# A change to a kernel

A Trainium2 kernel in Tile. Each change is traced through the code before it is run; then its result is given, and at the end why.

## The inputs

From the reference program:

~~~python
D_MODEL = 1024
BATCH = 1
SEQ = 512
DEPTH = 2
HEAD_DIM = 64
H_A = 8
KV_RANK = 128
H_IDX = 8
D_IDX = 64
TOPK_MAX = 256
H_B = 8
Q_BLOCK = 128
N_BUCKETS = 32
T5_MAX_DIST = 128
G_C = 8
CHUNK = 128
C_WIDTH = G_C * HEAD_DIM
G_D = 8
D_WIDTH = G_D * HEAD_DIM
CONV_W = 3
D_FF = 2816
N_EVEN = (DEPTH + 1) // 2
N_ODD = DEPTH // 2
ALPHA = (2.0 * DEPTH) ** 0.25
BETA = (8.0 * DEPTH) ** -0.25
LN_EPS = 1e-5
EVEN_WIDTHS = (H_A * HEAD_DIM, KV_RANK, H_IDX * D_IDX, D_IDX, H_IDX,
               H_B * HEAD_DIM, H_B * HEAD_DIM, H_B * HEAD_DIM, H_B)
ODD_WIDTHS = (C_WIDTH, C_WIDTH, D_WIDTH, D_WIDTH, D_WIDTH)
EVEN_PROJ = sum(EVEN_WIDTHS)
ODD_PROJ = sum(ODD_WIDTHS)
EVEN_MIX = H_A * HEAD_DIM + H_B * HEAD_DIM
ODD_MIX = C_WIDTH + D_WIDTH
kernel_name = "hybrid_dsa_fox_gmlp_shortconv_trunk"
_drawn_inputs = setup_inputs
def setup_inputs(seed: int = 0) -> dict:
    key = jax.random.key(seed)
    ks = jax.random.split(key, 18)
    def nrm(k, shape, scale):
        return jax.random.normal(k, shape, jnp.float32) * scale
    return {
        "x": nrm(ks[0], (BATCH, SEQ, D_MODEL), 1.0),
        "ln_g": 1.0 + nrm(ks[1], (DEPTH, 2, D_MODEL), 0.02),
        "ln_b": nrm(ks[2], (DEPTH, 2, D_MODEL), 0.02),
        "rel_bias": nrm(ks[3], (N_BUCKETS, H_A), 0.5),
        "ev_w_in": nrm(ks[4], (N_EVEN, D_MODEL, EVEN_PROJ), D_MODEL ** -0.5),
        "ev_w_uk": nrm(ks[5], (N_EVEN, H_A, KV_RANK, HEAD_DIM), KV_RANK ** -0.5),
        "ev_w_uv": nrm(ks[6], (N_EVEN, H_A, KV_RANK, HEAD_DIM), KV_RANK ** -0.5),
        "ev_b_f": jax.random.uniform(ks[7], (N_EVEN, H_B), jnp.float32, 1.0, 4.0),
        "ev_w_o": nrm(ks[8], (N_EVEN, EVEN_MIX, D_MODEL), BETA * EVEN_MIX ** -0.5),
        "od_w_in": nrm(ks[9], (N_ODD, D_MODEL, ODD_PROJ), D_MODEL ** -0.5),
        "od_sgu_g": 1.0 + nrm(ks[10], (N_ODD, G_C, HEAD_DIM), 0.02),
        "od_sgu_w": nrm(ks[11], (N_ODD, G_C, CHUNK, CHUNK), CHUNK ** -0.5),
        "od_sgu_b": 1.0 + nrm(ks[12], (N_ODD, G_C, CHUNK), 0.1),
        "od_conv_w": nrm(ks[13], (N_ODD, CONV_W, D_WIDTH), CONV_W ** -0.5),
        "od_w_o": nrm(ks[14], (N_ODD, ODD_MIX, D_MODEL), BETA * ODD_MIX ** -0.5),
        "ffn_w_up": nrm(ks[15], (DEPTH, D_MODEL, 2 * D_FF), D_MODEL ** -0.5),
        "ffn_conv_w": nrm(ks[16], (DEPTH, CONV_W, 2 * D_FF), CONV_W ** -0.5),
        "ffn_w_down": nrm(ks[17], (DEPTH, D_FF, D_MODEL), BETA * D_FF ** -0.5),
    }
def setup_inputs(seed=0):
    import zlib
    import numpy as np
    out = dict(_drawn_inputs(seed))
    spreads = {}
    factors = {'rel_bias': 3.304, 'od_sgu_g': 8.0, 'od_sgu_b': 3.646}
    for name, (base, spread) in spreads.items():
        noise = np.random.default_rng([zlib.crc32(name.encode()), seed]).standard_normal(out[name].shape)
        drawn = base * np.exp(spread * noise) if base else spread * noise
        out[name] = __import__('jax').numpy.asarray(drawn.astype(out[name].dtype))
    for name, factor in factors.items():
        out[name] = (out[name] * factor).astype(out[name].dtype)
    return out
~~~

## The kernel

This version passes the check below.

~~~python
import math
from contextlib import ExitStack
import numpy as np
import concourse.bass as bass
import concourse.tile as tile
from concourse import mybir
F32 = mybir.dt.float32
FR = mybir.dt.float32r
AF = mybir.ActivationFunctionType
ALU = mybir.AluOpType
PSUM = bass.MemoryType.PSUM
AFTER = mybir.DependencyInfo(mybir.DependencyClass.NoSync, mybir.DependencyReason.DATA)
S = 512
D = 1024
NCH = 4
HD = 64
NH = 8
TOPK = 128
FF = 2816
NFF = FF // 128
ALPHA = float(4.0 ** 0.25)
EPS = 1e-5
BIG = 1e30
TAIL = 4
SEQ = "L4BT2SDV3"
POOL_CUT = tuple(range(12, 23)) + (97, 98, 99)
S1, S2, S3, S4 = 4, 3, 1, 2
WARM, WARM2 = 7, 5
def _f(ap):
    return ap.bitcast(F32)
dve = [None]
class Stream:
    def __init__(self, nc, src, raw, parts, ahead):
        self.nc, self.src, self.raw, self.parts = nc, src, raw, parts
        self.n = src.shape[0]
        self.ahead = ahead
        self.got = {}
        self.pending = {}
        self.loaded = 0
        self.split_to = 0
        self.hooks = {}
        self.big = {}
        self.on_pool = ()
    def load_to(self, n):
        while self.loaded < min(n, self.n):
            t = self.raw.tile([128, 1024], F32, name="raw")
            self.nc.sync.dma_start(t, self.src[self.loaded])
            self.pending[self.loaded] = t
            self.loaded += 1
    def _split(self, i):
        nc = self.nc
        self.load_to(i + 1)
        t = self.pending.pop(i)
        if i in self.hooks:
            self.hooks.pop(i)(t)
        if i in self.big:
            q = self.big.pop(i)()
            hi, lo = (q[:, 2 * j:2 * j + 2].rearrange("p a b -> p (a b)") for j in range(2))
        else:
            hi = self.parts.tile([128, 1024], FR, name="whi")
            lo = self.parts.tile([128, 1024], FR, name="wlo")
        nc.scalar.copy(hi, t)
        if i in self.on_pool:
            nc.gpsimd.tensor_tensor(out=lo, in0=t, in1=_f(hi), op=ALU.subtract)
        else:
            dve[0] = nc.vector.tensor_tensor(out=lo, in0=t, in1=_f(hi), op=ALU.subtract)
        self.got[i] = (hi, lo)
    def ready(self, n):
        while self.split_to < min(n, self.n):
            self._split(self.split_to)
            self.split_to += 1
    def get(self, i):
        while self.split_to < min(i + 1 + self.ahead, self.n):
            self._split(self.split_to)
            self.split_to += 1
        return self.got.pop(i)
def _body(ctx, tc, A):
    nc = tc.nc
    E = ctx.enter_context
    cst = E(tc.tile_pool(name="cst", bufs=1))
    quads = E(tc.tile_pool(name="quads", bufs=13))
    rawp = E(tc.tile_pool(name="rawp", bufs=3))
    wp = E(tc.tile_pool(name="wp", bufs=3))
    tmp = E(tc.tile_pool(name="tmp", bufs=8))
    sm = E(tc.tile_pool(name="sm", bufs=4))
    dr = E(tc.tile_pool(name="dr", bufs=1, space=bass.MemoryType.DRAM))
    ps5 = E(tc.tile_pool(name="ps5", bufs=5, space=PSUM))
    ps3 = ExitStack()
    tri = ps3.enter_context(tc.tile_pool(name="tri", bufs=1, space=PSUM))
    more = []
    turnus = [0]
    def bank():
        turnus[0] += 1
        pool = more[0] if more and turnus[0] % 8 >= 5 else ps5
        return pool.tile([128, 512], F32, name="bank")
    def temp():
        return tmp.tile([128, 512], F32, name="temp")
    def quad(dt=FR):
        return quads.tile([128, 4, 512], dt, name="quad")
    ws = Stream(nc, A["ws"], rawp, wp, 2)
    ws.on_pool = POOL_CUT
    base = [0]
    def unit():
        i = base[0]
        base[0] += 1
        return ws.get(i)
    FIRST = 2
    misc = quad()
    xq = [[quad(), quad()], [quad(), quad()]]
    nc.vector.memset(_f(misc[:, 0]), 0.0)
    w0 = [(rawp.tile([128, 1024], F32, name="raw"), wp.tile([128, 1024], FR, name="whi"),
           wp.tile([128, 1024], FR, name="wlo")) for _ in range(FIRST)]
    def load_w(u, hf):
        c = slice(hf * 512, hf * 512 + 512)
        raw, hi, lo = (t[:, c] for t in w0[u])
        nc.sync.dma_start(raw, A["ws"][u][:, c])
        nc.scalar.copy(hi, raw)
        nc.vector.tensor_tensor(out=lo, in0=raw, in1=_f(hi), op=ALU.subtract)
    def load_x(k):
        r = temp()
        nc.sync.dma_start(r, A["xT"][:, k])
        hi, lo = xq[0][k // 4][:, k % 4], xq[1][k // 4][:, k % 4]
        nc.scalar.copy(hi, r)
        nc.vector.tensor_tensor(out=lo, in0=r, in1=_f(hi), op=ALU.subtract)
    load_w(0, 0)
    load_x(0)
    load_w(1, 0)
    for k in (1, 2, 3):
        load_x(k)
    load_w(0, 1)
    load_x(4)
    load_w(1, 1)
    for k in (5, 6, 7):
        load_x(k)
    ws.loaded = ws.split_to = base[0] = FIRST
    ident = cst.tile([128, 128], F32)
    nc.gpsimd.memset(ident, 1.0)
    nc.gpsimd.affine_select(out=ident, in_=ident, pattern=[[-1, 128]], compare_op=ALU.is_equal,
                            fill=0.0, base=0, channel_multiplier=1)
    mhalf = cst.tile([128, 1], F32)
    nc.vector.memset(mhalf, -0.5)
    mhalf8 = cst.tile([128, 8], F32)
    nc.vector.memset(mhalf8, -0.5)
    bf = cst.tile([128, 1], F32)
    nc.gpsimd.dma_start(bf[64:72], A["b_f"])
    def mm3(out, a, b, first, last):
        nc.tensor.matmul(out, a[0], b[0], start=first, stop=False)
        nc.tensor.matmul(out, a[0], b[1], start=False, stop=False)
        return nc.tensor.matmul(out, a[1], b[0], start=False, stop=last)
    def mms(out, a, b, first, last):
        for i, (u, v) in enumerate(((a[0], b[0]), (a[0], b[1]), (a[1], b[0]))):
            nc.tensor.matmul(out, u, v, start=first and i == 0, stop=last and i == 2)
            yield
    def both(*runs):
        runs = list(runs)
        while runs:
            for r in list(runs):
                if next(r, "end") == "end":
                    runs.remove(r)
    def xk(xt, k, a=0, b=S):
        return xt[0][k // 4][:, k % 4, a:b], xt[1][k // 4][:, k % 4, a:b]
    def wk(w, a, b):
        return w[0][:, a:b], w[1][:, a:b]
    def half(w, xt, p, a, b):
        for k in range(8):
            m = mm3(p[:, a:b], wk(w, k * 128, k * 128 + 128), xk(xt, k, a, b), k == 0, k == 7)
        return m
    def proj(w, xt):
        p = bank()
        half(w, xt, p, 0, S)
        return p
    def proj_steps(w, xt, p):
        for k in range(8):
            yield from mms(p, wk(w, k * 128, k * 128 + 128), xk(xt, k), k == 0, k == 7)
    last_mm = [None]
    def proj_t(us, xt, n):
        p = bank()
        for k in range(8):
            o = (k % 2) * 512
            last_mm[0] = mm3(p, xk(xt, k, n * 128, n * 128 + 128), wk(us[k // 2], o, o + 512), k == 0, k == 7)
        return p
    def cut2(hi, lo, p, scale=1.0):
        if scale == 1.0:
            nc.scalar.copy(hi, p)
            dve[0] = nc.vector.tensor_tensor(out=lo, in0=p, in1=_f(hi), op=ALU.subtract)
        else:
            nc.scalar.mul(hi, p, scale)
            dve[0] = nc.vector.scalar_tensor_tensor(out=lo, in0=p, scalar=scale, in1=_f(hi),
                                           op0=ALU.mult, op1=ALU.subtract)
    def load_gb(l, i):
        q = quad(F32)
        for s, src in enumerate((A["ln_g"], A["ln_b"])):
            nc.gpsimd.dma_start(q[:, 2 * s:2 * s + 2].rearrange("p a b -> p (a b)"),
                                src[l, i].partition_broadcast(128))
        return [q[:, j] for j in range(4)]
    def load_res(src, n):
        r = []
        for hf in range(2):
            t = temp()
            nc.gpsimd.dma_start(t, src[n * 128:n * 128 + 128, hf * 512:hf * 512 + 512])
            r.append(t)
        return r
    def ln_chunk(n, ph, res, gb, dst):
        st = sm.tile([128, 2, 6], F32, name="st")
        mv = sm.tile([128, 2], F32, name="mv")
        ve = sm.tile([128, 1], F32, name="ve")
        rs = sm.tile([128, 1], F32, name="rs")
        for hf in range(2):
            nc.vector.scalar_tensor_tensor(out=res[hf], in0=res[hf], scalar=ALPHA, in1=ph[hf],
                                           op0=ALU.mult, op1=ALU.add)
            nc.vector.bn_stats(st[:, hf], res[hf])
        nc.vector.bn_aggr(mv, st)
        nc.vector.tensor_scalar(ve, mv[:, 1:2], EPS, None, op0=ALU.add)
        nc.gpsimd.tensor_tensor(out=rs, in0=ve, in1=mhalf, op=ALU.pow)
        for hf in range(2):
            r = res[hf]
            nc.vector.scalar_tensor_tensor(out=r, in0=r, scalar=mv[:, 0:1], in1=gb[hf],
                                           op0=ALU.subtract, op1=ALU.mult)
            if n < NCH - 1:
                nc.scalar.mul(r, r, rs)
                nc.gpsimd.tensor_tensor(out=r, in0=r, in1=gb[2 + hf], op=ALU.add)
            else:
                nc.vector.scalar_tensor_tensor(out=r, in0=r, scalar=rs, in1=gb[2 + hf],
                                               op0=ALU.mult, op1=ALU.add)
            nc.sync.dma_start(dst[n * 128:n * 128 + 128, hf * 512:hf * 512 + 512], r)
    def ln_turn(n, res, xt, after):
        for hf in range(2):
            r = res[hf]
            p = bank()
            for j in range(4):
                t = nc.tensor.transpose(p[:, j * 128:j * 128 + 128], r[:, j * 128:j * 128 + 128], ident)
                if j == 0 and after is not None:
                    tc.add_manual_dep(t.ins, after.ins.name, AFTER, reason="behind the products that hide the norm")
            c = slice(n * 128, n * 128 + 128)
            cut2(xt[0][hf][:, :, c], xt[1][hf][:, :, c], p.rearrange("p (a b) -> p a b", a=4))
    def out_ln(lhs, nk, res_src, l, i, dst, nbig, last=False, begun=None):
        head = nk - TAIL
        if begun is None:
            pb = [[None, None] for _ in range(NCH)]
            for hf in range(2):
                for n in range(NCH):
                    pb[n][hf] = bank()
            for k in range(head, nk + (0 if last else nbig)):
                ws.big[base[0] + k] = quad
            for k in range(head):
                w = unit()
                for hf in range(2):
                    for n in range(NCH):
                        mm3(pb[n][hf], lhs(k, n), wk(w, hf * 512, hf * 512 + 512), k == 0, False)
        else:
            pb, run = begun
        us = [unit() for _ in range(TAIL)]
        gb = load_gb(l, i)
        xt = None if last else [[quad(), quad()], [quad(), quad()]]
        rs = []
        for n in range(NCH):
            rs.append(load_res(res_src, n))
            while begun is not None and pb[min(n + 1, NCH - 1)][1] is None and next(run, "end") != "end":
                pass
            for hf in range(2):
                for k in range(head, nk):
                    m = mm3(pb[n][hf], lhs(k, n), wk(us[k - head], hf * 512, hf * 512 + 512),
                            k == 0, k == nk - 1)
                if not last and hf == 0 and n >= 2:
                    ln_turn(n - 2, rs[n - 2], xt, m)
            ln_chunk(n, pb[n], rs[n], gb, dst)
            if not last:
                ws.ready(base[0] + n + 1)
        late = None if last else [lambda m, n=n: ln_turn(n, rs[n], xt, m) for n in (2, 3)]
        return xt, late
    def ffn(l, xt, late, res_src, dst, last):
        cw = fcw[l]
        with tc.tile_pool(name=f"ffx{l}", bufs=2) as fx:
            hq = []
            def conv(p, j):
                t = temp()
                nc.scalar.mul(t, p, cw[:, j, 2:3])
                nc.vector.scalar_tensor_tensor(out=t[:, 1:], in0=p[:, :S - 1], scalar=cw[:, j, 1:2], in1=t[:, 1:],
                                               op0=ALU.mult, op1=ALU.add)
                nc.vector.scalar_tensor_tensor(out=t[:, 2:], in0=p[:, :S - 2], scalar=cw[:, j, 0:1], in1=t[:, 2:],
                                               op0=ALU.mult, op1=ALU.add)
                return t
            for i in range(NFF):
                if i % 2 == 0:
                    hq.append(quad() if len(hq) < 9 else fx.tile([128, 4, 512], FR, name="quadx"))
                q = hq[-1]
                if i < 2:
                    if i == 0:
                        first = []
                        for j in range(4):
                            w = unit()
                            p = bank()
                            m = half(w, xt, p, 0, 256)
                            first.append((w, p))
                            if j % 2 == 1:
                                late[j // 2](m)
                        for w, p in first:
                            half(w, xt, p, 256, 512)
                    pg, pv = first[2 * i][1], first[2 * i + 1][1]
                else:
                    pg = proj(unit(), xt)
                    pv = proj(unit(), xt)
                tg = conv(pg, i)
                nc.scalar.activation(tg, tg, AF.Silu)
                tv = conv(pv, NFF + i)
                nc.vector.tensor_tensor(out=tv, in0=tg, in1=tv, op=ALU.mult)
                hi, lo = q[:, i % 2], q[:, 2 + i % 2]
                nc.scalar.copy(hi, tv)
                nc.vector.tensor_tensor(out=lo, in0=tv, in1=_f(hi), op=ALU.subtract)
            def lhs(k, n):
                c = slice(n * 128, n * 128 + 128)
                return hq[k // 2][:, k % 2, c], hq[k // 2][:, 2 + k % 2, c]
            return out_ln(lhs, NFF, res_src, l, 1, dst, 4, last)
    x1 = dr.tile([S, D], F32, name="x1")
    x2 = dr.tile([S, D], F32, name="x2")
    x3 = dr.tile([S, D], F32, name="x3")
    with ExitStack() as m0:
        M = m0.enter_context
        mc = M(tc.tile_pool(name="mc", bufs=1))
        dp = M(tc.tile_pool(name="dp", bufs=3))
        ptp = M(tc.tile_pool(name="ptp", bufs=2))
        OFF = [0, 128, 384, 768]
        oh = temp()
        nc.gpsimd.dma_start(oh[:32], A["onehot"])
        rb = mc.tile([32, NH], F32)
        nc.gpsimd.dma_start(rb, A["rel_bias"])
        q = bank()
        for _ in range(WARM):
            nc.tensor.matmul(q, misc[:, 0, :128], misc[:, 0], start=True, stop=True)
        p0 = [bank() for _ in range(FIRST)]
        for k in range(8):
            for u in range(FIRST):
                a = 128 if u else 0
                w = w0[u][1:]
                mm3(p0[u][:, a:], wk(w, k * 128, k * 128 + 128), xk(xq, k, a), k == 0, k == 7)
                if k == 0 and u == 0:
                    for _ in range(WARM2):
                        nc.tensor.matmul(q, misc[:, 0, :128], misc[:, 0], start=True, stop=True)
            if k == 6:
                p = bank()
                nc.tensor.matmul(p[:NH, :384], rb, oh[:32, :384], start=True, stop=True)
                t = temp()
                nc.vector.tensor_scalar(t[:NH, :384], p[:NH, :384], -1.0, None, op0=ALU.mult)
                tb_d = dr.tile([NH, 384], F32, name="tb_d")
                nc.gpsimd.dma_start(tb_d, t[:NH, :384])
                p = bank()
                nc.tensor.matmul(p[:, :NH], oh[:32, 384:512], rb, start=True, stop=True)
                far = mc.tile([128, NH], F32)
                nc.vector.tensor_scalar(far, p[:, :NH], -1.0, None, op0=ALU.mult)
        p = p0[0]
        cw = temp()
        nc.scalar.copy(cw, p)
        nc.scalar.copy(misc[0:64, 0], p[0:64])
        nc.vector.tensor_tensor(out=misc[0:64, 1], in0=p[0:64], in1=_f(misc[0:64, 0]), op=ALU.subtract)
        nc.scalar.copy(misc[64:128, 0], _f(misc[0:64, 0]))
        nc.vector.tensor_copy(misc[64:128, 1], _f(misc[0:64, 1]))
        z = temp()
        e = temp()
        one = temp()
        g = slice(64, 72)
        nc.scalar.activation(z[g], cw[g], AF.Identity, bias=bf[g])
        nc.vector.scalar_tensor_tensor(out=e[g], in0=z[g], scalar=-1.0, in1=z[g], op0=ALU.mult, op1=ALU.max)
        nc.scalar.activation(e[g], e[g], AF.Exp, scale=-1.0)
        nc.scalar.activation(e[g], e[g], AF.Ln, bias=1.0)
        nc.vector.scalar_tensor_tensor(out=z[g], in0=z[g], scalar=0.0, in1=e[g], op0=ALU.min, op1=ALU.subtract)
        nc.gpsimd.memset(one[g], 1.0)
        nc.vector.tensor_tensor_scan(out=cw[g], data0=one[g], data1=z[g], initial=0.0, op0=ALU.mult, op1=ALU.add)
        fk_d = dr.tile([NH, S], F32, name="fk_d")
        nc.gpsimd.dma_start(fk_d, cw[g])
        for k in range(8, 12):
            ws.big[k] = quad
        qi = [quad(), quad()]
        lt = slice(128, S)
        for m in range(4):
            if m < FIRST - 1:
                p = p0[1 + m]
            else:
                p = bank()
                half(unit(), xq, p, 128, S)
            for s, (a, b) in enumerate(((slice(0, 64), slice(64, 128)), (slice(64, 128), slice(0, 64)))):
                nc.scalar.mul(qi[s][a, m, lt], p[a, lt], float(HD ** -0.5))
                nc.vector.scalar_tensor_tensor(out=qi[s][b, m, lt], in0=p[a, lt], scalar=float(HD ** -0.5),
                                               in1=_f(qi[s][a, m, lt]), op0=ALU.mult, op1=ALU.subtract)
        p = proj(unit(), xq)
        cut2(misc[:, 2], misc[:, 3], p)
        c_hi, c_lo = misc[:, 2], misc[:, 3]
        p = bank()
        for n in range(NCH):
            nc.tensor.transpose(p[:, n * 128:n * 128 + 128], cw[:, n * 128:n * 128 + 128], ident)
        p3 = p.rearrange("p (a b) -> p a b", a=4)
        nfq = mc.tile([128, NCH, NH], F32)
        nc.scalar.mul(nfq, p3[:, :, 64:72], -1.0)
        wi = mc.tile([128, NCH, NH], F32)
        nc.scalar.mul(wi, p3[:, :, 96:104], float(NH ** -0.5))
        sel = [None] + [mc.tile([128, 128 * (j + 1)], F32, name=f"sel{j}") for j in (1, 2, 3)]
        def scores(j):
            n = 128 * (j + 1)
            for h in range(NH):
                c = slice(j * 128, j * 128 + 128)
                p = bank()
                for s in range(2):
                    nc.tensor.matmul(p[:, :n], qi[h % 2][:, h // 2, c], misc[:, s, :n], start=s == 0, stop=s == 1)
                t = temp()
                nc.scalar.activation(t[:, :n], p[:, :n], AF.Relu)
                s = wi[:, j, h:h + 1]
                if h == 0:
                    nc.vector.tensor_scalar(sel[j], t[:, :n], s, None, op0=ALU.mult)
                else:
                    nc.vector.scalar_tensor_tensor(out=sel[j], in0=t[:, :n], scalar=s, in1=sel[j],
                                                   op0=ALU.mult, op1=ALU.add)
            nc.gpsimd.affine_select(out=sel[j][:, n - 128:], in_=sel[j][:, n - 128:], pattern=[[-1, 128]],
                                    compare_op=ALU.is_ge, fill=-3e38, base=0, channel_multiplier=1)
        def choose():
            for j in (1, 2, 3):
                n = 128 * (j + 1)
                wk2 = temp()
                src = sel[j]
                for r in range(TOPK // 8):
                    m8 = sm.tile([128, 8], F32, name="m8")
                    m = nc.vector.max(out=m8, in_=src)
                    tc.add_manual_dep(m.ins, dve[0].ins.name, AFTER, reason="rounds keep pace with the products")
                    nc.vector.match_replace(out=wk2[:, :n], in_to_replace=m8, in_values=src, imm_value=-3.4e38)
                    src = wk2[:, :n]
                    yield
                nc.vector.tensor_tensor(out=sel[j], in0=wk2[:, :n], in1=sel[j], op=ALU.is_equal)
                nc.gpsimd.tensor_scalar(sel[j], sel[j], BIG, 0.0, op0=ALU.mult, op1=ALU.add)
        made = {}
        finished = set()
        bg = iter(())
        def step(n=1):
            for _ in range(n):
                next(bg, None)
        def pair_b(i):
            q = made[i] = quad()
            if i >= 1:
                ws.big[base[0] + 3] = quad
            for s, scale in ((0, -float(HD ** -0.5)), (2, 1.0)):
                w = unit()
                p = bank()
                for _ in proj_steps(w, xq, p):
                    yield
                cut2(q[:, s], q[:, s + 1], p, scale)
                if i < 2:
                    step(S2)
                yield
            finished.add(i)
        pair0 = pair_b(0)
        for _ in range(25):
            next(pair0)
        for j in (1, 2, 3):
            scores(j)
        tp_d = dr.tile([NH, 128, 384], F32, name="tp_d")
        nc.gpsimd.dma_start(tp_d, tb_d[:, None, :].to_broadcast([NH, 128, 384]))
        T5 = mc.tile([128, NH, 256], F32)
        nc.gpsimd.dma_start(T5, bass.AP(tensor=tp_d.tensor, offset=tp_d.offset + 127,
                                      ap=[[383, 128], [128 * 384, NH], [1, 256]]))
        nc.gpsimd.affine_select(out=T5[:, :, 128:], in_=T5[:, :, 128:], pattern=[[0, NH], [-1, 128]],
                                compare_op=ALU.is_ge, fill=BIG, base=0, channel_multiplier=1)
        bg = choose()
        for _ in pair0:
            pass
        us = [unit() for _ in range(4)]
        vB = [quad(), quad()]
        for n in range(NCH):
            p = proj_t(us, xq, n)
            cut2(vB[0][:, n], vB[1][:, n], p)
            step(S1)
        ukv = []
        vA = []
        def pair_a(i):
            if i == 0:
                step(100)
            if i == 0:
                ukv.append(unit())
                vA.extend([quad(), quad()])
                for n in range(NCH):
                    p = bank()
                    c = slice(n * 128, n * 128 + 128)
                    mm3(p, (c_hi[:, c], c_lo[:, c]), wk(ukv[0], 512, 1024), True, True)
                    cut2(vA[0][:, n], vA[1][:, n], p)
                    yield
            q = made[4 + i] = quad()
            p = bank()
            mm3(p, wk(ukv[0], i * 128, i * 128 + 128), (c_hi, c_lo), True, True)
            cut2(q[:, 2], q[:, 3], p)
            yield
            w = unit()
            p = bank()
            yield from proj_steps(w, xq, p)
            cut2(q[:, 0], q[:, 1], p, -float(HD ** -0.5))
            finished.add(4 + i)
        fks = []
        def load_fk(h):
            if h < NH:
                fks.append(temp())
                nc.sync.dma_start(fks[-1], fk_d[h].partition_broadcast(128))
        load_fk(0)
        load_fk(1)
        def bias_b(h):
            d = dp.tile([128, 1280], F32, name="d")
            fk = fks.pop(0)
            for j in range(NCH):
                n = 128 * (j + 1)
                o = OFF[j]
                nc.gpsimd.tensor_scalar(d[:, o:o + n], fk[:, :n], 1.0, nfq[:, j, h:h + 1],
                                        op0=ALU.mult, op1=ALU.add)
                nc.gpsimd.affine_select(out=d[:, o + n - 128:o + n], in_=d[:, o + n - 128:o + n],
                                        pattern=[[-1, 128]], compare_op=ALU.is_ge, fill=BIG, base=0,
                                        channel_multiplier=1)
            load_fk(h + 2)
            return d
        def bias_a(h):
            d = dp.tile([128, 1280], F32, name="d")
            nc.gpsimd.tensor_copy(d[:, :128], T5[:, h, 128:])
            for j in (1, 2, 3):
                n = 128 * (j + 1)
                o = OFF[j]
                nc.gpsimd.tensor_tensor(out=d[:, o + n - 256:o + n], in0=sel[j][:, n - 256:], in1=T5[:, h],
                                        op=ALU.add)
                if j > 1:
                    nc.gpsimd.tensor_scalar(d[:, o:o + n - 256], sel[j][:, :n - 256], 1.0, far[:, h:h + 1],
                                            op0=ALU.mult, op1=ALU.add)
            return d
        oq = []
        def dslice(d, j):
            return d[:, OFF[j]:OFF[j] + 128 * (j + 1)]
        st_ = {}
        biases = {}
        def bias(h):
            if h < 16:
                biases[h] = (bias_b if h < 8 else bias_a)(h % 8)
        def logits(h):
            q = made[h // 2]
            d = biases.pop(h)
            r = slice(64 * (h % 2), 64 * (h % 2) + 64)
            b01, b2, b3 = bank(), bank(), bank()
            lg = [b01[:, :128], b01[:, 128:384], b2[:, :384], b3]
            def run(j):
                n = 128 * (j + 1)
                c = slice(j * 128, j * 128 + 128)
                return mms(lg[j], (q[r, 0, c], q[r, 1, c]), (q[r, 2, :n], q[r, 3, :n]), True, True)
            both(run(0), run(2))
            both(run(1), run(3))
            st_[h] = (d, lg)
        rd_d = dr.tile([8, 2 * NCH, 128], F32, name="rd_d")
        rds = {}
        def soft(h):
            d, lg = st_[h]
            mn = sm.tile([128, 4], F32, name="mn")
            den = sm.tile([128, 4], F32, name="den")
            for j in range(NCH):
                dj = dslice(d, j)
                dve[0] = nc.vector.tensor_tensor_reduce(out=dj, in0=lg[j], in1=dj, scale=1.0, scalar=3e38,
                                               op0=ALU.add, op1=ALU.min, accum_out=mn[:, j:j + 1])
                nc.scalar.activation(dj, dj, AF.Exp, bias=mn[:, j:j + 1], scale=-1.0, accum_out=den[:, j:j + 1])
            st_[h] = (d, den)
        def soft2(h):
            d, den = st_[h]
            if h % 2 == 0:
                rds[h // 2] = sm.tile([128, 8], F32, name="rd")
            o = 4 * (h % 2)
            nc.vector.reciprocal(rds[h // 2][:, o:o + 4], den)
        PO = [0, 512, 896, 1152]
        def turn(h):
            d = st_[h][0]
            p = tri.tile([128, 1536], F32, name="tri")
            for i in range(NCH):
                for j in range(i, NCH):
                    o = PO[i] + (j - i) * 128
                    nc.tensor.transpose(p[:, o:o + 128], d[:, OFF[j] + i * 128:OFF[j] + i * 128 + 128], ident)
                    fill(1)
            if h % 2 == 1:
                nc.tensor.transpose(p[:8, 1280:1408], rds.pop(h // 2), ident)
                row = temp()[:8, :128]
                nc.scalar.copy(row, p[:8, 1280:1408])
                nc.scalar.dma_start(rd_d[h // 2], row)
            pt = ptp.tile([128, 2, 1280], FR, name="pt")
            cut2(pt[:, 0], pt[:, 1], p[:, :1280])
            st_[h] = pt
        oq = []
        ot = {}
        def values(h):
            pt = st_.pop(h)
            if h % 4 == 0:
                oq.append(quad())
            i = h // 2
            v = vB if h < 8 else vA
            b0 = 64 * (h % 2)
            r = slice(b0, b0 + 64)
            p = bank()
            m = b0 + 64
            hv = h % 8
            if h % 2 == 0:
                ot[i] = [temp()]
            t = ot[i][0]
            def run(k):
                f = slice(64 * hv - b0, 64 * hv + 64)
                c = slice(PO[k], PO[k] + 512 - 128 * k)
                return mms(p[:m, k * 128:], (v[0][:, k, f], v[1][:, k, f]), (pt[:, 0, c], pt[:, 1, c]),
                           k == 0, k == 2)
            both(run(0), run(3))
            both(run(1))
            both(run(2))
            nc.scalar.copy(t[r], p[r])
            if h % 2 == 1:
                rb = temp()
                for e in range(2):
                    nc.sync.dma_start(rb[64 * e:64 * e + 64], rd_d[i, 4 * e:4 * e + 4].rearrange(
                        "a b -> (a b)").partition_broadcast(64))
                ot[i].append(rb)
        def divide(i):
            t, rb = ot.pop(i)
            q = oq[i // 2]
            o = (q[:, i % 2], q[:, 2 + i % 2])
            eng = nc.gpsimd if i < 4 else nc.vector
            eng.tensor_tensor(out=t, in0=t, in1=rb, op=ALU.mult)
            nc.scalar.copy(o[0], t)
            eng.tensor_tensor(out=o[1], in0=t, in1=_f(o[0]), op=ALU.subtract)
        def work():
            for i in range(2, 4):
                yield from pair_b(i)
            for i in range(4):
                yield from pair_a(i)
        def lhs(k, n):
            c = slice(n * 128, n * 128 + 128)
            return oq[k // 2][:, k % 2, c], oq[k // 2][:, 2 + k % 2, c]
        pb = [[None, None] for _ in range(NCH)]
        def begin():
            us = [unit() for _ in range(4)]
            for n in range(NCH):
                for hf in range(2):
                    p = bank()
                    for k in range(4):
                        yield from mms(p, lhs(k, n), wk(us[k], hf * 512, hf * 512 + 512), k == 0, False)
                    pb[n][hf] = p
        begun = begin()
        for k in range(26, 33):
            ws.big[k] = quad
        for _ in pair_b(1):
            pass
        todo = work()
        def fill(n):
            for _ in range(n):
                next(todo, None)
        bias(0)
        for h in range(20):
            for c in SEQ:
                if c == "L" and h < 16:
                    while h // 2 not in finished and next(todo, "end") != "end":
                        pass
                    logits(h)
                    if h == 15:
                        for _ in todo:
                            pass
                        todo = begun
                elif c == "B":
                    bias(h + 1)
                elif c == "D" and h >= 4 and h % 2 == 0:
                    divide(h // 2 - 2)
                elif c == "S" and h < 16:
                    soft(h)
                    step(S3)
                    soft2(h)
                    step(S4)
                elif c == "T" and 1 <= h <= 16:
                    turn(h - 1)
                elif c == "V" and 2 <= h <= 17:
                    values(h - 2)
                elif c.isdigit():
                    fill(int(c))
        ps3.close()
        more.append(ps3.enter_context(tc.tile_pool(name="ps3", bufs=3, space=PSUM)))
        fcw = [None, None]
        for l in range(2):
            fcw[l] = cst.tile([128, 2 * NFF, 3], F32, name=f"fcw{l}")
            nc.gpsimd.dma_start(fcw[l], A["fcw"][l])
        xt, late = out_ln(lhs, 8, A["x"], 0, 0, x1, 2, begun=(pb, begun))
    xt, late = ffn(0, xt, late, x1, x2, False)
    with ExitStack() as m1:
        M = m1.enter_context
        mc = M(tc.tile_pool(name="mc1", bufs=1))
        vp = M(tc.tile_pool(name="vp", bufs=2))
        sg = mc.tile([128, 512], F32)
        nc.gpsimd.dma_start(sg, A["sgu_g"].partition_broadcast(128))
        sb = mc.tile([128, NH], F32)
        nc.gpsimd.dma_start(sb, A["sgu_b"])
        ocw = mc.tile([128, 4, 3], F32)
        nc.gpsimd.dma_start(ocw, A["ocw"])
        def mask_w(t):
            nc.gpsimd.affine_select(out=t, in_=t, pattern=[[0, 8], [1, 128]], compare_op=ALU.is_ge,
                                    fill=0.0, base=0, channel_multiplier=-1)
        ws.hooks[base[0] + 8] = mask_w
        us = [unit() for _ in range(4)]
        vq = [quad(), quad()]
        for n in range(NCH):
            p = proj_t(us, xt, n)
            if n < 2:
                late[n](last_mm[0])
            t = vp.tile([128, 8, HD], F32, name="vt")
            nc.scalar.activation(t.rearrange("p a b -> p (a b)"), p, AF.Gelu_apprx_tanh)
            st = sm.tile([128, 8, 6], F32, name="st8")
            mv = sm.tile([128, 8, 2], F32, name="mv8")
            ve = sm.tile([128, 8], F32, name="ve8")
            for gi in range(8):
                nc.vector.bn_stats(st[:, gi], t[:, gi])
                nc.vector.bn_aggr(mv[:, gi], st[:, gi])
            nc.vector.tensor_scalar(ve, mv[:, :, 1], EPS, None, op0=ALU.add)
            nc.gpsimd.tensor_tensor(out=ve, in0=ve, in1=mhalf8, op=ALU.pow)
            for gi in range(8):
                nc.vector.tensor_scalar(t[:, gi], t[:, gi], mv[:, gi, 0:1], ve[:, gi:gi + 1],
                                        op0=ALU.subtract, op1=ALU.mult)
            t = t.rearrange("p a b -> p (a b)")
            nc.vector.tensor_tensor(out=t, in0=t, in1=sg, op=ALU.mult)
            nc.scalar.copy(vq[0][:, n], t)
            nc.vector.tensor_tensor(out=vq[1][:, n], in0=t, in1=_f(vq[0][:, n]), op=ALU.subtract)
        us = [unit() for _ in range(4)]
        uq = quad(F32)
        for n in range(NCH):
            p = proj_t(us, xt, n)
            nc.scalar.activation(uq[:, n], p, AF.Gelu_apprx_tanh)
        w = unit()
        for gp in range(4):
            p = bank()
            for j in range(2):
                gi = 2 * gp + j
                f = slice(gi * HD, gi * HD + HD)
                mm3(p[:, j * 256:j * 256 + 256], wk(w, gi * 128, gi * 128 + 128),
                    (vq[0][:, :, f], vq[1][:, :, f]), True, True)
            for j in range(2):
                gi = 2 * gp + j
                f = slice(gi * HD, gi * HD + HD)
                nc.vector.scalar_tensor_tensor(
                    out=uq[:, :, f], in0=p[:, j * 256:j * 256 + 256].rearrange("p (a b) -> p a b", a=4),
                    scalar=sb[:, gi:gi + 1], in1=uq[:, :, f], op0=ALU.add, op1=ALU.mult)
        oq = [quad() for _ in range(4)]
        for i in range(4):
            pz = proj(unit(), xt)
            y = temp()
            nc.scalar.copy(y, pz)
            ft = i
            p = bank()
            for n in range(NCH):
                nc.tensor.transpose(p[:, n * 128:n * 128 + 128], uq[:, n, ft * 128:ft * 128 + 128], ident)
            cut2(oq[ft // 2][:, ft % 2], oq[ft // 2][:, 2 + ft % 2], p)
            pc = proj(unit(), xt)
            nc.vector.tensor_tensor(out=y, in0=pc, in1=y, op=ALU.mult)
            t = temp()
            nc.scalar.mul(t, y, ocw[:, i, 2:3])
            for dlt in (1, 2):
                nc.vector.scalar_tensor_tensor(out=t[:, dlt:], in0=y[:, :S - dlt], scalar=ocw[:, i, 2 - dlt:3 - dlt],
                                               in1=t[:, dlt:], op0=ALU.mult, op1=ALU.add)
            pb = proj(unit(), xt)
            nc.vector.tensor_tensor(out=t, in0=pb, in1=t, op=ALU.mult)
            q = oq[2 + i // 2]
            hi, lo = q[:, i % 2], q[:, 2 + i % 2]
            nc.scalar.copy(hi, t)
            nc.vector.tensor_tensor(out=lo, in0=t, in1=_f(hi), op=ALU.subtract)
        def lhs(k, n):
            c = slice(n * 128, n * 128 + 128)
            return oq[k // 2][:, k % 2, c], oq[k // 2][:, 2 + k % 2, c]
        xt, late = out_ln(lhs, 8, x2, 1, 0, x3, 2)
    ffn(1, xt, late, x3, A["out"], True)
    ps3.close()
def _fm(w):
    m = w.shape[1] // 128
    return w.reshape(8, 128, m, 128).transpose(2, 1, 0, 3).reshape(m, 128, 1024)
def _tm(w):
    return w.reshape(4, 2, 128, 512).transpose(0, 2, 1, 3).reshape(4, 128, 1024)
def _layout(I):
    f = {}
    ev, od = I["ev_w_in"][0], I["od_w_in"][0]
    o = np.cumsum([0, 512, 128, 512, 64, 8, 512, 512, 512, 8])
    q_a, c_kv, q_i, k_i, w_i, q_b, k_b, v_b, f_i = [ev[:, o[i]:o[i + 1]] for i in range(9)]
    zero = np.zeros((1024, 24), np.float32)
    u, v, g_b, g_c, z = [od[:, 512 * i:512 * i + 512] for i in range(5)]
    q_b, k_b, q_a, z, g_c, g_b = [_fm(t) for t in (q_b, k_b, q_a, z, g_c, g_b)]
    w_uk = I["ev_w_uk"][0].transpose(1, 0, 2).reshape(128, 512)
    w_uv = I["ev_w_uv"][0].transpose(1, 0, 2).reshape(128, 512)
    sgu = I["od_sgu_w"][0].transpose(2, 0, 1).reshape(1, 128, 1024)
    parts = [_fm(np.concatenate([k_i, f_i, zero, w_i, zero], 1)), _fm(q_i), _fm(c_kv), q_b[:1], k_b[:1], _tm(v_b)]
    for i in range(1, 4):
        parts += [q_b[i:i + 1], k_b[i:i + 1]]
    parts += [np.concatenate([w_uk, w_uv], 1)[None], q_a]
    wo = I["ev_w_o"][0].reshape(8, 128, 1024)
    parts += [wo[4:], wo[:4]]
    def ffn(l):
        up = _fm(I["ffn_w_up"][l])
        n = NFF
        inter = np.stack([up[:n], up[n:]], 1).reshape(2 * n, 128, 1024)
        return [inter, I["ffn_w_down"][l].reshape(n, 128, 1024)]
    parts += ffn(0)
    parts += [_tm(v), _tm(u), sgu]
    for i in range(4):
        parts += [z[i:i + 1], g_c[i:i + 1], g_b[i:i + 1]]
    parts += [I["od_w_o"][0].reshape(8, 128, 1024)]
    parts += ffn(1)
    f["ws"] = np.concatenate(parts, 0)
    x = I["x"][0]
    f["x"] = x
    f["xT"] = x.T.reshape(8, 128, S).transpose(1, 0, 2)
    f["ln_g"], f["ln_b"] = I["ln_g"], I["ln_b"]
    f["rel_bias"] = I["rel_bias"]
    f["b_f"] = I["ev_b_f"][0].reshape(NH, 1)
    f["fcw"] = I["ffn_conv_w"].reshape(2, 3, 2 * NFF, 128).transpose(0, 3, 2, 1)
    f["ocw"] = I["od_conv_w"][0].reshape(3, 4, 128).transpose(2, 1, 0)
    f["sgu_g"] = I["od_sgu_g"][0].reshape(512)
    f["sgu_b"] = I["od_sgu_b"][0].T
    oh = np.zeros((32, 512), np.float32)
    for i in range(384):
        n = max(255 - i, 0)
        b = n if n < 16 else min(31, 16 + int(np.log(np.float32(n) / np.float32(16)) / np.float32(math.log(8.0))
                                              * np.float32(16)))
        oh[b, i] = 1.0
    oh[31, 384:] = 1.0
    f["onehot"] = oh
    return {k: np.ascontiguousarray(v, dtype=np.float32) for k, v in f.items()}
def kernel(**inputs):
    import concourse.bacc as _bacc
    from concourse.bass_utils import run_bass_kernel_spmd as _run
    host = _layout({k: np.asarray(v) for k, v in inputs.items()})
    nc = _bacc.Bacc("TRN2", target_bir_lowering=False, num_devices=1)
    arrays, A = {}, {}
    for k, a in host.items():
        arrays[f"in_{k}_dram"] = a
        A[k] = nc.dram_tensor(f"in_{k}_dram", a.shape, mybir.dt.from_np(a.dtype), kind="ExternalInput").ap()
    A["out"] = nc.dram_tensor("out_0_dram", (S, D), F32, kind="ExternalOutput").ap()
    with tile.TileContext(nc, schedule_with_timeline_sim=True) as tc:
        with ExitStack() as ctx:
            _body(ctx, tc, A)
    r = _run(nc, [arrays], core_ids=[0])
    return np.asarray(r.results[0]["out_0_dram"]).reshape(1, S, D)
~~~

## The check

Each version is built for the chip and then run in the instruction-level simulator with its race detector on. The run must end, and the outputs must be finite and agree with the reference within bounds. A version can fail by a data race, a semaphore race, a deadlock, NaN or inf, wrong values, a read of memory that it has not written, or a refusal by the build. The simulator fills memory that was never written with NaN and refuses most reads of bytes that still belong to an earlier tile. Tile gives a tile its slot at its first write; tiles of one tag take their slots in the order in which the code first writes them, while other ready work may be reordered; a deadlock over slots is found when the kernel is built.

## Change 1, to the kernel above

~~~diff
--- before.py
+++ after.py
@@ -22,7 +22,8 @@
 EPS = 1e-5
 BIG = 1e30
 TAIL = 4
-SEQ = "L4BT2SDV3"
+SEQ = "L0 4 S0 T0 B0 L1 4 S1 V1 3 L2 2 S2 T1 B1 R0 R1 4 V0 D 3"
+GROUPS = ((3,), (2, 0), (1,))
 POOL_CUT = tuple(range(12, 23)) + (97, 98, 99)
 S1, S2, S3, S4 = 4, 3, 1, 2
 WARM, WARM2 = 7, 5
@@ -317,7 +318,8 @@
     with ExitStack() as m0:
         M = m0.enter_context
         mc = M(tc.tile_pool(name="mc", bufs=1))
-        dp = M(tc.tile_pool(name="dp", bufs=3))
+        dp = M(tc.tile_pool(name="dp", bufs=4))
+        t5p = M(tc.tile_pool(name="t5p", bufs=2))
         ptp = M(tc.tile_pool(name="ptp", bufs=2))
         OFF = [0, 128, 384, 768]
         oh = temp()
@@ -451,11 +453,13 @@
             scores(j)
         tp_d = dr.tile([NH, 128, 384], F32, name="tp_d")
         nc.gpsimd.dma_start(tp_d, tb_d[:, None, :].to_broadcast([NH, 128, 384]))
-        T5 = mc.tile([128, NH, 256], F32)
-        nc.gpsimd.dma_start(T5, bass.AP(tensor=tp_d.tensor, offset=tp_d.offset + 127,
-                                      ap=[[383, 128], [128 * 384, NH], [1, 256]]))
-        nc.gpsimd.affine_select(out=T5[:, :, 128:], in_=T5[:, :, 128:], pattern=[[0, NH], [-1, 128]],
-                                compare_op=ALU.is_ge, fill=BIG, base=0, channel_multiplier=1)
+        def load_t5(h):
+            t = t5p.tile([128, 256], F32, name="t5")
+            nc.sync.dma_start(t, bass.AP(tensor=tp_d.tensor, offset=tp_d.offset + 127 + 128 * 384 * h,
+                                         ap=[[383, 128], [1, 256]]))
+            nc.gpsimd.affine_select(out=t[:, 128:], in_=t[:, 128:], pattern=[[-1, 128]],
+                                    compare_op=ALU.is_ge, fill=BIG, base=0, channel_multiplier=1)
+            return t
         bg = choose()
         for _ in pair0:
             pass
@@ -511,11 +515,12 @@
             return d
         def bias_a(h):
             d = dp.tile([128, 1280], F32, name="d")
-            nc.gpsimd.tensor_copy(d[:, :128], T5[:, h, 128:])
+            t5 = load_t5(h)
+            nc.gpsimd.tensor_copy(d[:, :128], t5[:, 128:])
             for j in (1, 2, 3):
                 n = 128 * (j + 1)
                 o = OFF[j]
-                nc.gpsimd.tensor_tensor(out=d[:, o + n - 256:o + n], in0=sel[j][:, n - 256:], in1=T5[:, h],
+                nc.gpsimd.tensor_tensor(out=d[:, o + n - 256:o + n], in0=sel[j][:, n - 256:], in1=t5,
                                         op=ALU.add)
                 if j > 1:
                     nc.gpsimd.tensor_scalar(d[:, o:o + n - 256], sel[j][:, :n - 256], 1.0, far[:, h:h + 1],
@@ -529,33 +534,36 @@
         def bias(h):
             if h < 16:
                 biases[h] = (bias_b if h < 8 else bias_a)(h % 8)
-        def logits(h):
-            q = made[h // 2]
-            d = biases.pop(h)
-            r = slice(64 * (h % 2), 64 * (h % 2) + 64)
-            b01, b2, b3 = bank(), bank(), bank()
-            lg = [b01[:, :128], b01[:, 128:384], b2[:, :384], b3]
-            def run(j):
+        def logits(i, js):
+            q = made[i]
+            for x in range(2):
+                p = bank()
+                o = 0
+                for j in js:
+                    n = 128 * (j + 1)
+                    lgs[2 * i + x, j] = p[:, o:o + n]
+                    o += n
+            def run(j, x):
                 n = 128 * (j + 1)
                 c = slice(j * 128, j * 128 + 128)
-                return mms(lg[j], (q[r, 0, c], q[r, 1, c]), (q[r, 2, :n], q[r, 3, :n]), True, True)
-            both(run(0), run(2))
-            both(run(1), run(3))
-            st_[h] = (d, lg)
+                r = slice(64 * x, 64 * x + 64)
+                return mms(lgs[2 * i + x, j], (q[r, 0, c], q[r, 1, c]), (q[r, 2, :n], q[r, 3, :n]), True, True)
+            both(*[run(j, x) for j in js for x in range(2)])
+        lgs = {}
         rd_d = dr.tile([8, 2 * NCH, 128], F32, name="rd_d")
         rds = {}
-        def soft(h):
-            d, lg = st_[h]
-            mn = sm.tile([128, 4], F32, name="mn")
-            den = sm.tile([128, 4], F32, name="den")
-            for j in range(NCH):
-                dj = dslice(d, j)
-                dve[0] = nc.vector.tensor_tensor_reduce(out=dj, in0=lg[j], in1=dj, scale=1.0, scalar=3e38,
-                                               op0=ALU.add, op1=ALU.min, accum_out=mn[:, j:j + 1])
-                nc.scalar.activation(dj, dj, AF.Exp, bias=mn[:, j:j + 1], scale=-1.0, accum_out=den[:, j:j + 1])
-            st_[h] = (d, den)
+        def soft(i, js):
+            for h in (2 * i, 2 * i + 1):
+                if h not in st_:
+                    st_[h] = (biases.pop(h), sm.tile([128, 4], F32, name="den"), sm.tile([128, 4], F32, name="mn"))
+                d, den, mn = st_[h]
+                for j in js:
+                    dj = dslice(d, j)
+                    dve[0] = nc.vector.tensor_tensor_reduce(out=dj, in0=lgs.pop((h, j)), in1=dj, scale=1.0, scalar=3e38,
+                                                   op0=ALU.add, op1=ALU.min, accum_out=mn[:, j:j + 1])
+                    nc.scalar.activation(dj, dj, AF.Exp, bias=mn[:, j:j + 1], scale=-1.0, accum_out=den[:, j:j + 1])
         def soft2(h):
-            d, den = st_[h]
+            den = st_[h][1]
             if h % 2 == 0:
                 rds[h // 2] = sm.tile([128, 8], F32, name="rd")
             o = 4 * (h % 2)
@@ -643,31 +651,36 @@
             for _ in range(n):
                 next(todo, None)
         bias(0)
-        for h in range(20):
-            for c in SEQ:
-                if c == "L" and h < 16:
-                    while h // 2 not in finished and next(todo, "end") != "end":
+        bias(1)
+        for i in range(10):
+            for c in SEQ.split():
+                x = int(c[-1]) if c[0] in "TVR" else 0
+                if c.isdigit():
+                    fill(int(c))
+                elif c[0] == "L" and i < 8:
+                    while i not in finished and next(todo, "end") != "end":
                         pass
-                    logits(h)
-                    if h == 15:
+                    logits(i, GROUPS[int(c[1])])
+                    if i == 7 and c == "L2":
                         for _ in todo:
                             pass
                         todo = begun
-                elif c == "B":
-                    bias(h + 1)
-                elif c == "D" and h >= 4 and h % 2 == 0:
-                    divide(h // 2 - 2)
-                elif c == "S" and h < 16:
-                    soft(h)
-                    step(S3)
-                    soft2(h)
-                    step(S4)
-                elif c == "T" and 1 <= h <= 16:
-                    turn(h - 1)
-                elif c == "V" and 2 <= h <= 17:
-                    values(h - 2)
-                elif c.isdigit():
-                    fill(int(c))
+                elif c[0] == "S" and i < 8:
+                    soft(i, GROUPS[int(c[1])])
+                    step(1)
+                elif c[0] == "R" and i < 8:
+                    soft2(2 * i + x)
+                    step(1)
+                elif c[0] == "B" and i < 8:
+                    bias(2 * i + 2 + int(c[1]))
+                elif c[0] == "T" and 1 <= i <= 8:
+                    turn(2 * i - 2 + x)
+                elif c == "V1" and 2 <= i <= 9:
+                    values(2 * i - 3)
+                elif c == "V0" and 1 <= i <= 8:
+                    values(2 * i - 2)
+                elif c == "D" and i >= 2:
+                    divide(i - 2)
         ps3.close()
         more.append(ps3.enter_context(tc.tile_pool(name="ps3", bufs=3, space=PSUM)))
         fcw = [None, None]
~~~

### Trace

1. The hunks in order.
 - `SEQ` becomes a token list and `GROUPS = ((3,), (2, 0), (1,))` appears.
 - Pool `dp` goes from 3 to 4 slots, and pool `t5p` is new with 2 slots of 1024 B.
 - The resident `T5` (tag in `mc`) is replaced by `load_t5(h)`, which loads from `tp_d` on the sync queue; `bias_a` reads `t5`.
 - `logits(i, js)` now serves a pair of heads and a group of chunks, one PSUM `bank` per head. `soft(i, js)` takes groups, and `soft2` takes `den` from `st_[h][1]`.
 - The driver loop runs i = 0..9 over pairs, and moves the turnover to `todo = begun` to token `L2` of i = 7.

2. SBUF space: `dp` adds 5120 B and `t5p` adds 2048 B per partition, while `T5` frees 8·256·4 = 8192 B. The net is 1024 B less, so nothing grows.

3. `load_t5`: the largest element read within a head is 127 + 127·383 + 255 = 49023, below 128·384 = 49152, and the head offset is 128·384·h. The destination is `[128, 256]`. The DMA writes all of `t` before `affine_select` and the reads in `bias_a`. Two slots suffice, since each tile dies within one `bias_a`. No transpose or cast is asked of the sync queue. Closed.

4. Slots of `d`: `bias(0)` and `bias(1)` come first, then B0 and B1 of i = 0 make heads 2 and 3, filling four slots. At i = 1, T0 is `turn(0)`, the last reader of d0, and it stands before B0 (`bias(4)`); T1 is `turn(1)`, before B1 (`bias(5)`). The same holds at i = 6 for heads 10, 11, 14 and 15; at i = 7 `if h < 16` stops new ones. `den` and `mn` have four slots and at most four live heads. `pt` has two: at T0 of i only pt(2i−3) is live, V1 consumes it, then T1 takes the free slot.

5. Does every consumer find its producer? `values(2i-2)` at V0 follows T0 of the same trip; `values(2i-3)` at V1 follows T1 of the trip before. `divide(i-2)` at D needs `values(2i-3)`, which is V1 of that trip. At i = 9, V1 is `values(15)` and D is `divide(7)`. Names and tuple shapes agree: `turn` reads `st_[h][0]`, which is `d`.

6. PSUM accumulation inside `logits`. For js = (2, 0), each head's one bank holds j = 2 at columns 0:384 and j = 0 at columns 384:512. `both(*[run(j, x) for j in js for x in range(2)])` emits round robin: run(2,0), run(2,1), run(0,0), run(0,1), then round two. Each run is `mms(..., True, True)`, so its first product has start set. Is that safe with two open groups in one bank? The Trainium skill's PSUM page says that a first matmul clears the written bits over the whole 2 KiB bank in the quadrants written, and that another open group's next matmul then overwrites instead of adding.

7. Following that: run(2,x) writes hi·hi, run(0,x) clears the bank's bits, and run(2,x)'s second product (hi·lo) overwrites columns 0:384. The hi·hi part of chunk 2's logits is lost for every head. The removed code paired `run(0), run(2)` in `b01` and `b2`, and `run(1), run(3)` in `b01` and `b3`, so no bank had two open groups. On a chip this gives finite wrong logits in that emitted order.

8. Banks of tag `bank` in `ps5`: five slots. `more` is empty until `more.append(...)` after the loop, so every `bank()` here draws on those five. An `L` takes two banks and the matching `S` reads them soon after; a projection in `work` holds one. Ordinary trips fit.

9. The end of the loop is different, because banks taken in `begin()` are not released there. Each holds `mms(..., k == 0, False)` for k = 0..3, that is 12 steps per bank, and stays live until `out_ln` adds k = 4..7 and `ln_chunk` reads it. How many are open when the last heads need a bank?

10. Count of `fill` steps after `todo = begun` at `L2` of i = 7. A `turn` gives 10.
 - i = 7: "2" gives 2, T1 (`turn(13)`) 12, "4" 16. V0 is `values(12)`, with two `begin` banks open. "3" gives 19.
 - i = 8: "4" 23, T0 (`turn(14)`) 33, "4" 37. V1 is `values(13)`: step 37 opened the fourth bank, so this takes the fifth slot and returns it on `nc.scalar.copy(t[r], p[r])`. "3" 40, "2" 42, T1 (`turn(15)`) 52, which opens the fifth `begin` bank at step 49. "4" gives 56. V0 is `values(14)`.

11. At `values(14)` all five slots belong to `pb[0][0]`, `pb[0][1]`, `pb[1][0]`, `pb[1][1]` and `pb[2][0]`. Its `p = bank()` needs a sixth. First writes within a tag keep code order, so it cannot jump ahead of the fifth `begin` bank, and `begin` has data to go on: `lhs` for k < 4 reads `oq[0]` and `oq[1]`, complete by `divide(3)` at i = 5.

12. Can any of the five be released first? The earliest release is `ln_chunk(0, pb[0], ...)`. It needs the products `lhs(k, 0)` for k = 4..7, which read `oq[2]` and `oq[3]`. Those include `divide(7)`, whose `t` is the copy out of `values(14)`'s bank. So `values(14)` waits for `pb[0]` and `pb[0]` waits for `values(14)`. Reordering other ready work does not break the circle.

13. Check against the passing loop: turnover at h = 15; steps per trip with a turn are 4 + 10 + 2 + 3 = 19. `values(14)` at h = 16 comes after 19 + 16 = 35 steps, three banks; `values(15)` at h = 17 comes after 44 steps, four banks plus its own, exactly five. A sixth `begin` bank opens only at step 61, with no head left to serve, and can wait for `ln_chunk(0)`. The counting method therefore agrees with a build that passes.

14. Ranking. Two faults stand: the bank with two open start-flagged groups, giving wrong values on a chip, and the slot cycle on `bank`. The cycle follows from code order and five slots, on every schedule, and a slot deadlock is found while the kernel is built, before any value is computed. The forecast is a deadlock, with the two open groups behind it should the cycle somehow resolve.

Verdict before the run: it deadlocks (chance of passing: 3 in 100).

### Result

The version deadlocked.

~~~text
DeadlockException: Deadlock detected!
Tile bank_2576 (needed by I-2578, InstMatmult from kernel.py::153) is waiting for a slot of tag 'bank' (without tag= or offset=, a tile's tag is its name) of pool 'ps5' (bufs=5); all of that tag's slots are held by bank_2422, bank_2460, bank_2495, bank_2519, bank_2557.
Tile quad_2667 (needed by I-2668, InstDMACopy from kernel.py::194) is waiting for a slot of tag 'quad' (without tag= or offset=, a tile's tag is its name) of pool 'quads' (bufs=13); all of that tag's slots are held by quad_1292, quad_1560, quad_1561, quad_1774, quad_2161, quad_2409, quad_2414, quad_2419, quad_2465, quad_2649, quad_2654, quad_2659, quad_2664.
Tile whi_2849 (needed by I-2851, InstTensorCopy from kernel.py::63) is waiting for a slot of tag 'whi' (without tag= or offset=, a tile's tag is its name) of pool 'wp' (bufs=3); all of that tag's slots are held by whi_1876, whi_2004, whi_2403.
Tile raw_3021 (needed by I-3022, InstDMACopy from kernel.py::48) is waiting for a slot of tag 'raw' (without tag= or offset=, a tile's tag is its name) of pool 'rawp' (bufs=3); all of that tag's slots are held by raw_2847, raw_2912, raw_2990.
If the tiles on a line above must be live at the same time, raise bufs= for their tag or give some of them another tag.
  line 840, in kernel: with tile.TileContext(nc, schedule_with_timeline_sim=True) as tc:
~~~

## Trying a fix

Steps 10 to 12 found it: bank_2576 is the `p` of `values(14)`, and bank_2422, 2460, 2495, 2519, 2557 are the five open `begin` banks. The quad, whi and raw waits queue behind that. Steps 6 and 7's interleaved groups are mended too.

~~~diff
--- before.py
+++ after.py
@@ -549,5 +549,6 @@
                 r = slice(64 * x, 64 * x + 64)
                 return mms(lgs[2 * i + x, j], (q[r, 0, c], q[r, 1, c]), (q[r, 2, :n], q[r, 3, :n]), True, True)
-            both(*[run(j, x) for j in js for x in range(2)])
+            for j in js:
+                both(*[run(j, x) for x in range(2)])
         lgs = {}
         rd_d = dr.tile([8, 2 * NCH, 128], F32, name="rd_d")
@@ -657,5 +658,5 @@
                 x = int(c[-1]) if c[0] in "TVR" else 0
                 if c.isdigit():
-                    fill(int(c))
+                    fill(int(c) if i < 8 else 0)
                 elif c[0] == "L" and i < 8:
                     while i not in finished and next(todo, "end") != "end":
~~~

After the turnover, i = 7 still gives 19 steps and the two turns at i = 8 give 20, so `values(14)` and `values(15)` both come after 39 steps: four `begin` banks plus their own, exactly five. `out_ln` draws the remaining steps itself. Chunk 2 now finishes before chunk 0 sets start in the same bank. The risk is the later `begin` banks landing differently in `ps5` and `ps3`; releases by `ln_chunk` in code order should serve them. Chance of passing: 86 in 100.

The patched version passed the check.

The run confirms both forecast points: the build gets past the slot wait and the values agree, in the check and not on a chip. The patch cures the slot cycle. It gives up the numeric fills at i = 8 and 9, 20 steps each, which `out_ln` draws later. No run tested either hunk alone; the `logits` hunk changes neither the banks taken nor the count of fill steps, so the end of the slot wait comes from the `fill` hunk. `begin()` itself still has no cap, so another `SEQ` needs a new count.

## Why change 1 failed

The deciding rule is that tiles of one tag take their slots in the order of first writes, here over five `bufs`. It comes from the text of the check. Before the change, the fills left three `begin` banks open at `values(14)` and four at `values(15)`, so each found a slot.

For the second fault, the rule is that no start-flagged product may come between two products of another group in the same bank and quadrant.

On a chip. The build stops while the instructions are being ordered, so no program exists and nothing reaches a chip.

The trace in hindsight. The forecast of a deadlock was right, and steps 10 to 12 decided it. Step 13's recount of the passing kernel (35 and 44 steps) also holds. The second fault, in steps 6 and 7, rests on the PSUM page of the Trainium skill. Its effect was not seen, since the build stopped first. The patched version does not have it: `for j in js:` finishes one chunk before the next starts in that bank, and the two heads use different banks.

To carry over. When a change alters the pace of a background generator that keeps tiles of a tag live, such as PSUM banks, recount the slots it holds at each later foreground tile of that tag against `bufs`, and check whether their release depends on that foreground work.
